# A change to a kernel

A Trainium2 kernel in raw Bass. Each change is traced through the code before it is run; then its result is given, and at the end why.

## The inputs

From the reference program:

~~~python
D_MODEL = 1024
BATCH = 1
SEQ = 1024
DEPTH = 1
DEC_BATCH = 8
DEC_SEQ = 8
PAST_LEN = 4096
PAGE_SIZE = 128
MLA_HEADS = 8
NOPE_DIM = 64
ROPE_DIM = 32
V_DIM = 64
Q_LORA = 384
KV_LORA = 256
MLA_WIDTH = MLA_HEADS * V_DIM
MLA_SCALE = (NOPE_DIM + ROPE_DIM) ** -0.5
ROPE_THETA = 10000.0
Q_BLOCK = 128
CONV_DIM = D_MODEL // 2
CONV_WIDTH = 3
MEM_LEN = 256
X_HEADS = 4
X_HEAD_DIM = 128
X_WIDTH = X_HEADS * X_HEAD_DIM
X_SCALE = X_HEAD_DIM ** -0.5
N_BRANCH = 3
NORM_EPS = 1e-6
DEEPNORM_ALPHA = (2 * DEPTH) ** 0.25
DEEPNORM_BETA = (8 * DEPTH) ** -0.25
NEG_INF = -1e30
SPLIT_SIZES = (Q_LORA, KV_LORA, ROPE_DIM, MLA_WIDTH,
               CONV_DIM, CONV_DIM, CONV_DIM, CONV_DIM,
               X_WIDTH, X_WIDTH, N_BRANCH * D_MODEL)
IN_COLS = int(sum(SPLIT_SIZES))
SPLIT_POINTS = tuple(int(v) for v in np.cumsum(SPLIT_SIZES)[:-1])
kernel_name = "hybrid_mla_shortconv_memxattn_step"
~~~

The reference program's inputs, by name, type and shape:

~~~text
x_prompt: float32 [1, 1024, 1024]
x_sample: float32 [8, 8, 1024]
mem_prompt: float32 [1, 256, 1024]
cache_ckv: float32 [1, 320, 128, 256]
cache_kr: float32 [1, 320, 128, 32]
cache_conv: float32 [1, 8, 2, 512]
cache_mem_k: float32 [1, 8, 256, 4, 128]
cache_mem_v: float32 [1, 8, 256, 4, 128]
page_table: int32 [8, 32]
w_in: float32 [1, 1024, 7328]
q_norm_g: float32 [1, 384]
kv_norm_g: float32 [1, 256]
w_uq: float32 [1, 384, 768]
w_uk: float32 [1, 256, 8, 64]
w_uv: float32 [1, 256, 8, 64]
conv_w: float32 [1, 3, 512]
w_mk: float32 [1, 1024, 512]
w_mv: float32 [1, 1024, 512]
w_p_mla: float32 [1, 512, 1024]
w_p_conv: float32 [1, 512, 1024]
w_p_x: float32 [1, 512, 1024]
w_o: float32 [1, 1024, 1024]
ln_g: float32 [1, 1024]
ln_b: float32 [1, 1024]
~~~

## The kernel

This version passes the check below. Parts that the changes do not touch are left out, as marked.

~~~python
from contextlib import ExitStack
import numpy as np
import concourse.bass as bass
from concourse import mybir
F32 = mybir.dt.float32
F32R = mybir.dt.float32r
I32 = mybir.dt.int32
ALU = mybir.AluOpType
ACT = mybir.ActivationFunctionType
AX = mybir.AxisListType.X
P = 128
BANK = 512
# ... lines 13 to 15 left out
SEQ, DECB, DECS, MEM = 1024, 8, 8, 256
CONV_W = 3
NS = DECB * DECS
T = SEQ + NS
NPT = SEQ // P
NT = NPT + 1
PAST, PAGE = 4096, 128
# ... lines 23 to 28 left out
MLAW, CONVD, XH, XD = H * VD, D // 2, 4, 128
# ... lines 30 to 51 left out
def rows(i):
    return P if i < NPT else NS
# ... lines 54 to 57 left out
        self.nc, self.at = nc, at
# ... lines 59 to 65 left out
def project_latents(nc, ps, a, k, at):
# ... lines 67 to 86 left out
    assert w_at + 4 * (2 * QT * H * QK + 4 * CT * H * VD) <= w_at + 8 * KT * LAT
# ... lines 88 to 104 left out
    assert k["qkv_at"] + 3 * size <= w_at + 8 * KT * LAT and k["w_end"] + size <= k["top"] - 4 * 3 * P
# ... lines 106 to 111 left out
    with ExitStack() as c:
# ... lines 113 to 128 left out
        block = c.enter_context(nc.Block())
        @block.sync
        def _(sp):
# ... lines 132 to 155 left out
            def x_dma(i):
                if i >= 2:
                    sp.wait_ge(turned, i - 1)
                src = a["x_prompt"][0, i * P:(i + 1) * P] if i < NPT else a["x_sample"].rearrange("b s d -> (b s) d")
# ... lines 160 to 324 left out
        def _(dve):
# ... lines 326 to 337 left out
            def make(n):
# ... lines 339 to 343 left out
                elif n < 4:
# ... lines 345 to 403 left out
            for tt, r in ((slice(0, NPT), P), (slice(NPT, NT), NS)):
# ... lines 405 to 409 left out
            dve.tensor_tensor(kr[:, 0:NPT], krt[:, 0:NPT], krs[:, 0:NPT], ALU.add)
            dve.tensor_tensor(kr[0:NS, NPT], krt[0:NS, NPT], krs[0:NS, NPT], ALU.add)
            make(NGR // 2 + 6)
            dve.wait_ge(normed, NT)
            dve.tensor_copy(k["cn"][:, :], tok[0:NS, NPT, QL:QL + KVL])
# ... lines 415 to 445 left out
def make_qkv(nc, ps, a, k, at, block):
    uqh, uql, kvh, kvl, kr, tok = k["uqh"], k["uql"], k["kvh"], k["kvl"], k["kr"], k["tok"]
    assert at <= k["qkv_at"] - 4 * (2 * QT * H * QK + 4 * CT * H * VD)
# ... lines 449 to 452 left out
    assert m.at <= k["high"]
# ... lines 454 to 460 left out
    assert m.at <= k["top"] - 4 * 3 * P
    order = [NPT] + list(range(NPT))
    LAST = NPT
    with ExitStack() as c:
# ... lines 465 to 483 left out
        def _(sp):
            sp.dma_start(a["new_ckv_p"][0, 0].rearrange("(t p) c -> p t c", p=P),
                         tok[:, 0:NPT, QL:QL + KVL]).then_inc(out, 16)
            sp.dma_start(a["new_ckv_s"][0].rearrange("b s c -> (b s) c"),
                         tok[0:NS, NPT, QL:QL + KVL]).then_inc(out, 16)
            sp.dma_start(a["new_kr_p"][0, 0].rearrange("(t p) c -> p t c", p=P), kr[:, 0:NPT, :]).then_inc(out, 16)
            sp.dma_start(a["new_kr_s"][0].rearrange("b s c -> (b s) c"), kr[0:NS, NPT, :]).then_inc(out, 16)
            sp.wait_ge(out, 64)
        @block.tensor
        def _(pe):
            def turn(p):
# ... lines 495 to 503 left out
                if i == NPT:
# ... lines 505 to 561 left out
        def _(act):
            def hi(p):
# ... lines 564 to 571 left out
                if i < NPT:
# ... lines 573 to 577 left out
            def keep_q(p):
# ... lines 579 to 581 left out
                for half in range(2):
                    cols = slice(half * 4 * QK, (half + 1) * 4 * QK)
                    last = nc.scalar.activation(k["q"][:, i, cols] if i < NPT else k["q_s"][:, cols],
# ... lines 585 to 618 left out
        def _(dve):
# ... lines 620 to 631 left out
            def rope(p):
# ... lines 633 to 637 left out
                qr = (k["q"][:, i, :] if i < NPT else k["q_s"][:, :]).rearrange("p (h n) -> p h n", n=QK)[:, :, NOPE:QK]
# ... lines 639 to 668 left out
def prompt_attention(nc, ps, a, k, at, block):
    m = Map(nc, k["y_at"])
    k["w_mk"] = m("p4_w_mk", [P, KT, XW])
    k["mem"] = Map(nc, k["top"])("p4_mem", [P, MEM // P, D])
    m = Map(nc, at)
    qh, ql, kh, kl = k["split"]
    PR, PT, LAG = 8, 4, 3
    QB = 2 * P
    pr = m("p3_pr", [P, PR, SEQ])
    pt = m("p3_pt", [P, PT, BANK])
    low = m("p3_low", [VD, 2, QB])
    nmax, tot, rec = m("p3_nmax", [P, PR]), m("p3_tot", [P, PR]), m("p3_rec", [P, PR])
    assert m.at <= k["split_at"]
    blocks = [(h, j) for h in range(H) for j in BLOCKS]
    NB = len(blocks)
# ... lines 684 to 689 stand in the diff
    PAIRS = [[((0, 0), (0, 1)), ((0, 2), (0, 3))], [((1, 0), (2, 0))], [((2, 1), (2, 2))], [((3, 0), (3, 1))]]
    def pairs(g):
        if not 0 <= g < NB:
            return []
        return [[("chunk", g - g % 4 + b, m) for b, m in pair] for pair in PAIRS[g % 4]]
    def chunks(g):
        return [item for pair in pairs(g) for item in pair]
    by_pe = lambda g: [item for item in turns(g) if item[2] < 2]
    ring = []
    for g in range(NB + LAG):
        ring += chunks(g - LAG)[:2] + by_pe(g) + chunks(g - LAG)[2:]
    place = {r: p for p, r in enumerate(ring)}
    chunk_no = {r: c for c, r in enumerate([r for r in ring if r[0] == "chunk"])}
# ... lines 703 to 707 left out
        both = [(2 * m, 0), (2 * m, 1), (2 * m + 1, 0), (2 * m + 1, 1)]
        return both if m < j else [both[0], both[1], both[3]]
    with ExitStack() as c:
# ... lines 711 to 713 left out
        scored, masked, maxed, exped, recd, normed = (sem("scored"), sem("masked"), sem("maxed"), sem("exped"),
# ... lines 715 to 718 left out
        def wait_out(eng, item):
            if item[0] == "turn":
                eng.wait_ge(lo_done, turn_no[item] + 1)
            else:
                eng.wait_ge((pt_act, pt_dve)[chunk_no[item] % 2], chunk_no[item] // 2 + 1)
# ... lines 724 to 741 left out
        def _(pe):
# ... lines 743 to 748 left out
                    i = (part % 2) * 4 + j
                    src = k["q"][:, i, n * QK:(n + 1) * QK]
                    last = pe.transpose(ps[0:QK, 4 + p % 2, j * P:(j + 1) * P], src, k["ident"][:, :])
                last.then_inc(turned, 1)
            def turn_probs(item):
                _, g, m = item
                p = place[item]
                wait_out(pe, ring[p - 2])
                if m == 0:
                    pe.wait_ge(normed, 2 * g + 2)
                for x, (kt, e) in enumerate(members(item)):
                    last = pe.transpose(ps[:, 4 + p % 2, x * P:(x + 1) * P],
                                        pr[:, (2 * g + e) % PR, kt * P:(kt + 1) * P], k["ident"][:, :])
# ... lines 762 to 774 stand in the diff
                q = slice(i * P, (i + 1) * P)
                for ck in range(i // 4 + 1):
                    k0, kn = ck * BANK, min(BANK, (i + 1) * P - ck * BANK)
                    for j, (x, w) in enumerate(((qh, kh), (qh, kl), (ql, kh))):
                        last = pe.matmul(ps[:, b + ck, 0:kn], x[:, s, q], w[:, s, k0:k0 + kn],
                                         start=(j == 0), stop=(j == 2))
                last.then_inc(scored, 1)
            def values(item):
                _, g, m = item
                h, j = blocks[g]
                c = chunk_no[item]
                wait_out(pe, item)
                if c == 0:
                    pe.wait_ge(k_kept, H)
                    pe.wait_ge(v_kept, NPT)
# ... lines 790 to 798 left out
            for g in range(NB + LAG):
# ... lines 800 to 805 left out
                if g == 0:
                    pe.wait_ge(k_kept, 6)
                    keys_product(pe, ps, k, 6)
                    pe.wait_ge(v_kept, NPT)
# ... lines 810 to 824 left out
        def _(act):
            def high(item):
                if item[2] < 2:
                    act.wait_ge(turned, place[item] + 1)
                else:
                    act.wait_ge(k_kept, H // 2 + item[1] // 2 + 1)
                if item[1] >= 2:
                    act.wait_ge(scored, (item[1] - 1) * NPT)
                src, hi, _ = turn_ends(item)
                nc.scalar.activation(hi, src, ACT.Copy).then_inc(hi_done, 1)
            def keep(item):
                c = chunk_no[item]
                act.wait_ge(turned, place[item] + 1)
                if c >= PT:
                    act.wait_ge(valued, c - PT + 1)
# ... lines 840 to 846 stand in the diff
                    act.wait_ge(recd, n - PR + 1)
                src = ps[:, b:b + n_chunks(n), :].rearrange("p b w -> p (b w)")
                nc.scalar.activation(pr[:, n % PR, 0:w], src[:, 0:w], ACT.Exp, bias=nmax[:, n % PR:n % PR + 1],
                                     accum_out=tot[:, n % PR:n % PR + 1]).then_inc(exped, 1)
            def keep_low(g):
                q0 = 0 if blocks[g][1] else P
                act.wait_ge(valued, chunk_no[("chunk", g, blocks[g][1])] + 1)
                if g >= 2:
                    act.wait_ge(y_done, g - 1)
                nc.scalar.activation(low[:, g % 2, q0:QB], ps[VD:2 * VD, 6 + g % 2, q0:QB], ACT.Copy).then_inc(low_done, 1)
            for g in range(NB + LAG + 1):
                mine = [item for item in chunks(g - LAG) if chunk_no[item] % 2 == 0]
                if 1 <= g <= NB:
                    exp(2 * g - 1)
# ... lines 861 to 863 left out
                for item in mine[:1]:
                    keep(item)
# ... lines 866 to 869 left out
                for item in mine[1:]:
                    keep(item)
                if g > LAG:
                    keep_low(g - LAG - 1)
        @block.vector
        def _(dve):
            def lower(item):
                dve.wait_ge(hi_done, turn_no[item] + 1)
                src, hi, lo = turn_ends(item)
                dve.tensor_tensor(lo, src, f32(hi), ALU.subtract).then_inc(lo_done, 1)
            def keep(item):
                c = chunk_no[item]
                dve.wait_ge(turned, place[item] + 1)
                if c >= PT:
                    dve.wait_ge(valued, c - PT + 1)
# ... lines 885 to 891 stand in the diff
                src = ps[:, b:b + n_chunks(n), :].rearrange("p b w -> p (b w)")
                dve.tensor_tensor(src[:, w - P:w], src[:, w - P:w], k["causal"][:, :], ALU.add).then_inc(masked, 1)
                dve.wait_ge(masked, n + 1)
                dve.tensor_reduce(nmax[:, n % PR:n % PR + 1], src[:, 0:w], AX, ALU.max, negate=True).then_inc(maxed, 1)
            def recip(n):
                dve.wait_ge(exped, n + 1)
                if n >= PR:
                    dve.wait_ge(normed, n - PR + 1)
                dve.reciprocal(rec[:, n % PR:n % PR + 1], tot[:, n % PR:n % PR + 1]).then_inc(recd, 1)
            def join(g):
                h, j = blocks[g]
                q0 = 0 if j else P
                out = k["y_mla"][(h % 2) * VD:(h % 2 + 1) * VD, h // 2, j * QB:(j + 1) * QB]
                if g == 0:
# ... lines 906 to 911 left out
            for g in range(NB + LAG + 1):
# ... lines 913 to 917 left out
                for item in mine[:1]:
                    keep(item)
# ... lines 920 to 925 left out
                for item in mine[1:]:
                    keep(item)
# ... lines 928 to 930 left out
        def _(pool):
            for n in range(NU):
                w = (units[n][1] + 1) * P
# ... lines 934 to 938 left out
S, LAG, AHEAD, NSC, IN_FLIGHT = 4, G, 6, G + 4, 4
# ... lines 940 to 942 left out
def decode_space(nc, k, at):
# ... lines 944 to 952 left out
    assert m.at <= e["end"]
# ... lines 954 to 997 left out
def cross_prompt(nc, ps, a, k, at, e, clear_old):
# ... lines 999 to 1009 left out
    assert m.at <= k["dec_at"]
# ... lines 1011 to 1013 left out
    assert m.at <= TOP - 4 * 2 * CT * H * VD
    KV_BANK, LAT_BANK, KT_BANK = ((7, 4), (5, 6)), (1, 2), (0, 3)
    units = [(4 * b + i, h) for b in range(NPT // 4) for h in range(XH) for i in range(4)]
    NU = len(units)
    k["y_x_rest"] = (*units[NU - 4], 5 + (NU // 4 - 1) % 2)
    with ExitStack() as c:
# ... lines 1020 to 1029 left out
        scored, maxed, exped, recd = sem("scored"), sem("maxed"), sem("exped"), sem("recd")
        normed, p_turned, pt_done = sem("normed"), sem("p_turned"), sem("pt_done")
        o_done, y_kept, q_stored = sem("o_done"), sem("y_kept"), sem("q_stored")
        block = c.enter_context(nc.Block())
# ... lines 1034 to 1056 left out
        def _(pe):
# ... lines 1058 to 1104 left out
            def scores(n):
                i, h = units[n]
                if n >= 3:
                    pe.wait_ge(exped, n - 2)
# ... lines 1109 to 1119 left out
            def values(f):
                _, h = units[4 * f]
# ... lines 1122 to 1124 left out
                if f >= 2:
                    pe.wait_ge(y_kept, f - 1)
# ... lines 1127 to 1129 left out
                last.then_inc(o_done, 1)
            for n in range(NU + 6):
                if n < NU:
                    scores(n)
                if 3 <= n < NU + 3:
# ... lines 1135 to 1138 left out
        def _(act):
# ... lines 1140 to 1157 left out
            def exp(n):
# ... lines 1159 to 1162 left out
                nc.scalar.activation(pr[:, n % PR, :], ps[:, n % 3, 0:MEM], ACT.Exp, bias=nmax[:, n % PR:n % PR + 1],
                                     accum_out=tot[:, n % PR:n % PR + 1]).then_inc(exped, 1)
            def keep_probs(pair):
                f = pair // 2
                act.wait_ge(p_turned, 2 * pair + 2)
                if f >= 2:
                    act.wait_ge(o_done, f - 1)
# ... lines 1170 to 1172 left out
            def keep_y(f):
                i, h = units[4 * f]
                act.wait_ge(o_done, f + 1)
                nc.scalar.activation(k["y_x"][:, h, i * P:i * P + BANK], ps[:, 5 + f % 2, :], ACT.Copy).then_inc(y_kept, 1)
            for n in range(NU + 6):
                if n < NU:
                    exp(n)
                if n >= 4 and n % 2 == 0 and n - 4 < NU:
                    keep_probs((n - 4) // 2)
                if n >= 11 and n % 4 == 3 and n // 4 - 2 < NU // 4 - 1:
                    keep_y(n // 4 - 2)
        @block.vector
        def _(dve):
# ... lines 1186 to 1230 left out
            for n in range(NU + 1):
                if n < NU:
                    dve.wait_ge(scored, n + 1)
                    if n >= PR:
                        dve.wait_ge(exped, n - PR + 1)
                    dve.tensor_reduce(nmax[:, n % PR:n % PR + 1], ps[:, n % 3, 0:MEM], AX, ALU.max,
                                      negate=True).then_inc(maxed, 1)
                if n:
                    q = (n - 1) % PR
                    dve.wait_ge(exped, n)
# ... lines 1241 to 1282 left out
def late_space(nc, k, e, at, dec_at):
# ... lines 1284 to 1286 left out
    assert m.at <= k["dec_at"]
    m = Map(nc, at)
    late["q"] = m("p6_q", [P, DECB, XH, P // XH])
    assert m.at <= at + 4 * (2 * NT * ROPE + CT * NS + NS + KVL) == dec_at
# ... lines 1291 to 1300 left out
    def x_free(blk, part):
        lo = x_at + X_AT[blk, part] * X_BLOCK
        size = 4 * ROWK * KVL
        assert e["raw_r_end"] <= lo and lo + X_BLOCK <= e["end"] + NAT * size
# ... lines 1305 to 1309 left out
def decode_attention(nc, ps, a, k, at, e, late, clear_old):
# ... lines 1311 to 1334 left out
    assert m.at <= k["kv_at"]
    with ExitStack() as c:
# ... lines 1337 to 1339 left out
        upper, shifted, low_max, maxed, exped = (sem("upper"), sem("shifted"), sem("low_max"), sem("maxed"),
                                                 sem("exped"))
# ... lines 1342 to 1348 left out
        block = c.enter_context(nc.Block())
# ... lines 1350 to 1374 left out
        def _(pe):
            def turn_side(j):
# ... lines 1377 to 1380 left out
                pe.wait_ge(exped, j * (G + 1) + 1)
# ... lines 1382 to 1384 left out
                if 0 < j < DECB - 1:
                    last = turn_out(j - 1)
                last.then_inc(side_turned, 1)
            def turn_out(b):
                pe.wait_ge(o_normed, b + 1)
                for t in range(CT):
                    last = pe.matmul(ps[:, SIDE, (1 + t) * R:(2 + t) * R], on[:, t * P:(t + 1) * P], pair_id[:, :],
                                     start=True, stop=True)
                return last
# ... lines 1394 to 1428 left out
            def turn_probs(p):
                pe.wait_ge(exped, p // G * (G + 1) + 3 + p % G)
# ... lines 1431 to 1455 left out
            for n in range(0, NG, S):
# ... lines 1457 to 1464 left out
                elif p > 0 and p % G == 0:
# ... lines 1466 to 1479 left out
            for p in range(NG - G, NG, 2):
# ... lines 1481 to 1483 left out
                if p == NG - G:
                    pe.wait_ge(side_kept, DECB)
                    turn_out(DECB - 2).then_inc(o_turned, 1)
            pe.wait_ge(o_placed, 1)
            turn_out(DECB - 1).then_inc(o_turned, 1)
# ... lines 1489 to 1498 left out
        def _(act):
# ... lines 1500 to 1513 left out
            def exps(b, g):
# ... lines 1515 to 1519 left out
                nc.scalar.activation(x, x, ACT.Exp, bias=nmax[0:r, b % 2:b % 2 + 1],
                                     accum_out=tots[0:r, b % 2, g + 1:g + 2]).then_inc(exped, 1)
# ... lines 1522 to 1547 left out
        def _(dve):
# ... lines 1549 to 1567 left out
            def keep_scores(n):
# ... lines 1569 to 1576 left out
                if g == G - 1:
# ... lines 1578 to 1591 left out
                    elif b >= 2:
                        dve.wait_ge(exped, (b - 1) * (G + 1))
# ... lines 1594 to 1601 left out
            def total(b):
                s = b % 2
                one = lambda x, lo, hi: x[lo:hi, s:s + 1]
                dve.wait_ge(exped, (b + 1) * (G + 1))
# ... lines 1606 to 1685 left out
NGRP, NPROD, NW, RAW, RST = 24, 7, 3, 3, 7
X_OF = (B11, T1, T2, B21, T3, B22, T4)
A11, S1, S2, A12, S3, S4, A22 = range(NPROD)
# ... lines 1689 to 1692 left out
def merge_space(nc, k, at, late):
# ... lines 1694 to 1710 left out
    assert m.at <= late["x_at"]
# ... lines 1712 to 1727 left out
def w_source(e, q):
# ... lines 1729 to 1735 left out
    return {A11: raw_half(e, 2 * g, 0), A12: raw_half(e, 2 * g + 1, 0), A22: raw_half(e, 2 * g + 1, 1)}[i]
def wait_raw(eng, e, n):
    eng.wait_ge(e["w_got"][n % RAW], 16 * (n // RAW + 1))
def wait_source(eng, e, q):
    if q >= NQ1:
        wait_raw(eng, e, RU1 + (q - NQ1) // 2)
        return
    g, i = divmod(q, NPROD)
    if i in (A11, A12, A22):
        wait_raw(eng, e, 2 * g + (i != A11))
    else:
        eng.wait_ge(e["s_done"], 4 * g + (S1, S2, S3, S4).index(i) + 1)
# ... lines 1748 to 1754 left out
def w_sum(dve, e, g, i):
# ... lines 1756 to 1763 left out
    elif i == S2:
# ... lines 1765 to 1768 left out
    elif i == S3:
        dve.wait_ge(e["w_lo"], NPROD * g + S1 + 1)
        dve.wait_ge(e["s_done"], 4 * g + 2)
        op = dve.tensor_tensor(first[:, :, :], raw_half(e, n, 0), raw_half(e, n, 1), ALU.subtract)
    else:
        dve.wait_ge(e["w_lo"], NPROD * g + S2 + 1)
        op = dve.tensor_tensor(second[:, :, :], raw_half(e, n + 1, 0), second[:, :, :], ALU.subtract)
    op.then_inc(e["s_done"], 1)
def wait_raw_free(sp, e, n):
    if n < RAW:
        return
    old = n - RAW
    if old < RU1:
        g = old // 2
        sp.wait_ge(e["s_done"], 4 * g + 3 + old % 2)
# ... lines 1784 to 1790 stand in the diff
    cc, ccT, cw = Map(nc, cc_at)("p6_cc", [2 * DECB, CONVD]), e["ccT"], e["cw"]
    groups = merge_groups()
    MT = MEM // P
    R = P // XH
    kv_late = m("p6_kv", [P, DECB - FIRST, 2, MT, XW])
    kT = m("p6_kT", [P, 2, XH, MEM])
    q = e["q"]
    pr = m("p6_pr", [P, 2, MEM])
    assert m.at <= e["cw_end"] - 4 * (4 * 2 * DECB + 16) and e["cw_end"] <= k["kv_at"] < e["x_at"] < cc_at
    m = Map(nc, k["small_at"])
    pt = m("p6_pt", [P, 2, MT, P])
    o = m("p6_o", [P, 2, XD])
    nmax, tot, rec = m("p6_nmax", [P, 2]), m("p6_tot", [P, 2]), m("p6_rec", [P, 2])
    assert m.at <= k["y_at"]
    def kv(b):
        if b < KV_EARLY:
            return e["kv"][:, b]
        return e["kv_mid"][:, b - KV_EARLY] if b < FIRST else kv_late[:, b - FIRST]
    with ExitStack() as c:
        sem = lambda n: k["sem"]("p6_" + n)
        kv_in = k["kv_early"] + [sem(f"kv_in{b}") for b in range(FIRST, DECB)]
        k_turned, kt_low, kt_high, scored, maxed, exped, recd = (
            sem("k_turned"), sem("kt_low"), sem("kt_high"), sem("scored"), sem("maxed"), sem("exped"), sem("recd"))
        p_turned, pt_done, o_done, o_kept, o_turned, y_kept = (sem("p_turned"), sem("pt_done"), sem("o_done"),
# ... lines 1815 to 1821 stand in the diff
                    stage(b)
        @block.sync
        def _(sp):
            for b in range(FIRST, DECB):
                load_mem(sp, a, kv(b), b, kv_in[b])
            sp.dma_start(cc[:, :], a["cache_conv"][0].rearrange("b k c -> (b k) c")).then_inc(got, 16)
            for w in range(CONV_W):
                sp.dma_start(cw[:, w, :], a["conv_w"][0, w].rearrange("(t p) -> p t", p=P),
                             allow_slow_non_contiguous=True).then_inc(got, 16)
            load_x(sp, k, e, B21, 1)
            load_x(sp, k, e, T3, 1)
            for n in range(2):
                sp.wait_ge(o_done, KV_EARLY + n + 1)
                load_raw(sp, a, e, groups, n)
# ... lines 1836 to 1838 left out
        def _(pe):
# ... lines 1840 to 1849 left out
            def scores(b):
                pe.wait_ge(kt_low, b + 1)
                pe.wait_ge(kt_high, b + 1)
                if b:
                    pe.wait_ge(exped, b)
# ... lines 1855 to 1858 left out
            def turn_probs(b):
                pe.wait_ge(exped, b + 1)
# ... lines 1861 to 1865 left out
            def values(b):
# ... lines 1867 to 1872 left out
                                         kv(b)[:, 1, j, h * XD:(h + 1) * XD], start=(j == 0), stop=(j == MT - 1),
                                         tile_position=(0, h * R))
                last.then_inc(o_done, 1)
            def turn_out(b):
                pe.wait_ge(o_kept, b + 1)
                if not b:
                    pe.wait_ge(y_copied, 1)
                if b:
                    pe.wait_ge(y_kept, b)
                pe.transpose(ps[:, 7, 0:P], o[:, b % 2, :], k["ident"][:, :]).then_inc(o_turned, 1)
            def turn_conv():
                pe.wait_ge(got, 16 * (1 + CONV_W))
                pe.wait_ge(kt_low, DECB - 1)
                for j in range(4):
# ... lines 1887 to 1896 stand in the diff
                act.wait_ge(k_turned, b + 1)
                if b >= 2:
                    act.wait_ge(scored, b - 1)
                nc.scalar.activation(kT[:, b % 2, 2:4, :].rearrange("p h w -> p (h w)"), ps[:, 2 * (b % 2) + 1, :],
                                     ACT.Copy).then_inc(kt_high, 1)
            def exps(b):
                act.wait_ge(maxed, b + 1)
                if b >= 2:
                    act.wait_ge(p_turned, b - 1)
                    act.wait_ge(recd, b - 1)
                nc.scalar.activation(pr[:, b % 2, :], ps[:, 4, 0:MEM], ACT.Exp, bias=nmax[:, b % 2:b % 2 + 1],
                                     accum_out=tot[:, b % 2:b % 2 + 1]).then_inc(exped, 1)
            def keep_probs(b):
                act.wait_ge(p_turned, b + 1)
                if b >= 2:
                    act.wait_ge(o_done, b - 1)
# ... lines 1913 to 1922 left out
            act.wait_ge(o_done, KV_EARLY + KV_MID)
            w_high(nc, act, e, 0)
            act.wait_ge(cc_turned, 1)
            nc.scalar.activation(ccT[:, :, :].rearrange("p j w -> p (j w)"), ps[:, 0, 0:8 * DECB], ACT.Copy
                                 ).then_inc(cc_kept, 1)
        @block.vector
        def _(dve):
# ... lines 1930 to 1935 left out
            def maxima(b):
                dve.wait_ge(scored, b + 1)
                if b >= 2:
                    dve.wait_ge(exped, b - 1)
                dve.tensor_reduce(nmax[:, b % 2:b % 2 + 1], ps[:, 4, 0:MEM], AX, ALU.max, negate=True
                                  ).then_inc(maxed, 1)
            def inverse(b):
                dve.wait_ge(exped, b + 1)
# ... lines 1944 to 1946 left out
            def normalise(b):
                dve.wait_ge(o_done, b + 1)
# ... lines 1949 to 1951 left out
                dve.tensor_scalar(o[:, b % 2, :], ps[:, 6, 0:XD], rec[:, b % 2:b % 2 + 1], None, ALU.mult
                                  ).then_inc(o_kept, 1)
            def keep_y(b):
                dve.wait_ge(o_turned, b + 1)
                src = ps[:, 7, 0:P].rearrange("p (h w) -> p h w", w=R)
                dve.tensor_copy(k["y_x"][:, :, SEQ + b * DECS:SEQ + (b + 1) * DECS], src[:, :, 0:DECS]).then_inc(y_kept, 1)
            for r in range(DECB + 4):
                in_step(((r, keys), (r - 1, maxima), (r - 3, normalise), (r - 2, inverse), (r - 4, keep_y)))
                if r in (5, 7):
                    split_low(dve, e, (r - 5) // 2)
                if r == DECB + 2:
                    dve.wait_ge(k_turned, FIRST + 1)
                    w_sum(dve, e, 0, S1)
# ... lines 1965 to 1971 stand in the diff
    temp = {0: e["s1"], 1: e["p5"], 2: e["u2"]}
    x_at = e["x_at"]
    block_at = lambda blk, part: x_at + X_AT[blk, part] * X_BLOCK
    slabs = lambda name, places, shape, dt=F32: [Map(nc, at)(f"{name}{n}", shape, dt) for n, at in enumerate(places)]
    mt = Map(nc, x_at)("p7_mt", [P, KT, T])
    mh = Map(nc, x_at)("p8_mh", [P, KT, T], F32R)
    assert x_at + 4 * KT * T == block_at(T2, 1) == block_at(B22, 0) + X_BLOCK
    set0 = [block_at(B11, 0) + 4 * T * z for z in range(8)]
    set1 = [block_at(B21, 0) + 4 * T * z for z in range(6)] + [block_at(T3, 1) + 4 * T * z for z in range(2)]
    uh = [slabs(f"p7_uh{z}_", at[:4], [P, T], F32R) for z, at in enumerate((set0, set1))]
    ul = [slabs(f"p7_ul{z}_", at[4:], [P, T], F32R) for z, at in enumerate((set0, set1))]
    ring_at = [block_at(T2, 0), block_at(T2, 0) + 4 * T, block_at(T2, 1), block_at(T2, 1) + 4 * T]
    ring = slabs("p7_ring", ring_at, [P, T])
# ... lines 1985 to 1987 left out
    assert slab_at[4] + 4 * T <= x_at
# ... lines 1989 to 1998 left out
    assert t.at <= set0[-1] + 4 * T
# ... lines 2000 to 2004 left out
    assert t.at <= k["y_at"]
# ... lines 2006 to 2012 left out
    STARTS = (A11, S1, A12)
# ... lines 2014 to 2028 left out
    with ExitStack() as c:
# ... lines 2030 to 2033 left out
        added = [sem("c11_kept"), sem("c22_kept"), sem("c12_kept")]
        c21_kept, sg_done, gate_done, used = sem("c21_kept"), sem("sg_done"), sem("gate_done"), sem("used")
        g_out = [sem(f"g_out{z}") for z in range(RST)]
        u_out = [sem("u_out0"), sem("u_out1")]
        conv_step, silu, cleared = sem("conv_step"), sem("silu"), sem("cleared")
        piece_done, freed, summed, zed = sem("piece_done"), sem("freed"), sem("summed"), sem("zed")
        ring_in, gy_in, u1_in = [sem(f"ring_in{z}") for z in range(4)], [sem(f"gy_in{d}") for d in range(4)], sem("u1_in")
        uh_done, ul_done, mh_done, ml_done = sem("uh_done"), sem("ul_done"), sem("mh_done"), sem("ml_done")
        oh_done, ol_done, raw_o_in = sem("oh_done"), sem("ol_done"), [sem("raw_o_in0"), sem("raw_o_in1")]
        ln_in, out_c, shifted = sem("ln_in"), k["stored"][2], sem("shifted")
        w_o_in, m_whole = sem("w_o_in"), sem("m_whole")
        r_in, out = [sem("r_in0"), sem("r_in1")], k["stored"][3:5]
        st_turned, st_kept = sem("st_turned"), sem("st_kept")
# ... lines 2047 to 2053 stand in the diff
            s = slot_of(g, o, second)
            if kinds[g] != "gate":
                if s >= RST:
                    eng.wait_ge(used, s - RST + 1)
            elif s < RST:
                eng.wait_ge(used, USED)
            else:
                eng.wait_ge(g_out[s % RST], 16 * (s // RST))
        def wait_gates(eng, places):
            for z in places:
                eng.wait_ge(g_out[z], 16 * sum(s % RST == z for s in range(4 * (NGRP - GATES))))
        def dest(g, o, second=0):
            tile, half = tile_half(o)
            if kinds[g] == "c":
                return cols(co[:, tile, :], half)
            return slots[:, slot_of(g, o, second) % RST]
        def wait_dest(eng, g, o):
            if kinds[g] == "c":
                if groups[g][2]:
                    eng.wait_ge(u_out[tile_half(o)[0]], 16)
            else:
                wait_slot(eng, g, o)
        @block.sync
        def _(sp):
# ... lines 2078 to 2099 left out
                        sp.wait_ge(freed, NP * (p - 3))
                    sp.dma_start(ring[p % 4][:, :], k["g_kept"][BRANCHES[bi], d]).then_inc(ring_in[p % 4], 16)
                    return
                if d >= 4:
                    sp.wait_ge(gy_in[d - 4], 16)
                if d >= 6:
                    sp.wait_ge(freed, NP * (2 * KT - 2 + d - 6 + 1))
                sp.dma_start(gy[d][:, :], k["g_kept"][BRANCHES[bi], d]).then_inc(gy_in[d % 4], 16)
            def load_w_o(t):
                if t < 2:
                    sp.wait_ge(freed, NP * (2 * KT - 3 + t))
                else:
                    sp.wait_ge(ol_done, t - 1)
                sp.dma_start(raw_o[t % 2][:, :], a["w_o"][0][t * P:(t + 1) * P]).then_inc(raw_o_in[t % 2], 16)
# ... lines 2114 to 2119 stand in the diff
                if g and groups[g - 1][:2] == ("z", 1):
                    store_u(g - 1, 0)
                    store_u(g - 1, 1)
                next_raw(2 * g + 4)
                if g >= GATES:
                    store_gate(g, 0)
                    store_gate(g, 1)
                    if g == NGRP - 1:
                        for p in range(4):
                            load_gate(p)
                    store_gate(g, 2)
                    store_gate(g, 3)
            next_raw(RU1 + 3)
            sp.wait_ge(ul_done, 4)
# ... lines 2134 to 2177 left out
                if i + 2 < NT:
                    r_dma(i + 2)
                sp.wait_ge(ready, i + 1)
                if i < NT - 1:
                    sp.dma_start(x_src(i, "y_p", "y_s"), hb[0:rows(i), i % 2, :]).then_inc(out[i % 2], 16)
            for part, half in two:
                sp.dma_start(x_src(NT - 1, "y_p", "y_s")[:, half], hb[part, (NT - 1) % 2, 0:BANK]
                             ).then_inc(out[(NT - 1) % 2], 16)
            sp.wait_ge(out_c, 32)
            sp.wait_ge(out[0], 16 * ((NT + 1) // 2 + 1))
            sp.wait_ge(out[1], 16 * (NT // 2))
        @block.tensor
        def _(pe):
# ... lines 2191 to 2196 stand in the diff
                        pe.wait_ge(e["x_in"][X_OF[i]], e["x_all"][X_OF[i]])
                if i == A11 and g >= 2:
                    pe.wait_ge(c21_kept, g - 1)
                elif i == S1 and g:
                    pe.wait_ge(added[2], g)
                elif i == S2:
                    pe.wait_ge(kept[0], g + 1)
                elif i == A12 and g:
                    pe.wait_ge(added[0], g)
                elif i == S3:
                    pe.wait_ge(kept[2], g + 1)
                elif i == S4:
                    pe.wait_ge(kept[1], g + 1)
                elif i == A22:
                    pe.wait_ge(added[1], g + 1)
                pe.wait_ge(w_hi, q + 1)
                pe.wait_ge(w_lo, q + 1)
                xh, xl = x[X_OF[i]]
                lo = banks(g, CHAIN[i]).start
                for z in range(2):
                    for t in range(KH):
                        for n, (part, v) in enumerate(((0, xh), (0, xl), (1, xh))):
                            last = pe.matmul(ps[:, lo + z, 0:PW], w[:, q % NW, part, t, :], v[:, t, z * PW:(z + 1) * PW],
                                             start=(i in STARTS and t == 0 and n == 0), stop=(t == KH - 1 and n == 2),
                                             skip_group_check=(i not in STARTS))
                last.then_inc(prod_done, 1)
# ... lines 2223 to 2228 stand in the diff
                pe.wait_ge(w_hi, q + 1)
                pe.wait_ge(w_lo, q + 1)
                for n, (t0, tn) in enumerate(PIECES):
                    g = NP * p + n
                    if g == 0:
                        pe.wait_ge(c21_kept, NGRP - 1)
                        pe.wait_ge(added[0], NGRP)
                    elif g == 4:
                        pe.wait_ge(added[2], NGRP)
                    elif g == 6:
                        pe.wait_ge(added[1], NGRP)
                        pe.wait_ge(c21_kept, NGRP)
                    elif g >= 8:
# ... lines 2242 to 2251 left out
            for i in range(NT):
# ... lines 2253 to 2255 left out
                elif i == 1:
# ... lines 2257 to 2262 left out
                if i == NT - 1:
# ... lines 2264 to 2269 left out
                    last.then_inc(o_done, 1)
# ... lines 2271 to 2282 left out
                last.then_inc(o_done, 1)
        @block.scalar
        def _(act):
            def keep(g, i):
# ... lines 2287 to 2303 left out
                func = ACT.Sigmoid if kinds[g] == "gate" else ACT.Copy
                nc.scalar.activation(dest(g, 3), sums(g, 0), func).then_inc(c21_kept, 1)
            def u_high(bi, j):
                if bi == 0:
                    act.wait_ge(prod_done, NQ1 - NPROD + S1 + 1)
                elif bi == 1:
                    act.wait_ge(prod_done, NQ1 - NPROD + S3 + 1)
                else:
                    act.wait_ge(u1_in, 64)
                    act.wait_ge(piece_done, NP * KT)
                if bi < 2:
                    act.wait_ge(used, USED)
                nc.scalar.activation(uh[bi % 2][j][:, :], u_src[bi][:, j, :], ACT.Copy).then_inc(uh_done, 1)
            def w_o_high(t):
# ... lines 2318 to 2323 stand in the diff
            for g in range(NGRP):
                for i in range(NPROD):
                    q = NPROD * g + i
                    act.wait_ge(prod_done, q + 1)
                    if i < 3:
                        keep(g, i)
                    elif i > 3:
                        sigmoid(g, i - 4)
                    if i == A22:
                        last_block(g)
                    w_high(nc, act, e, q + NW)
                    if g == 0 and i == 3:
                        split_high(nc, act, e, 3)
                    if g == NGRP - 1 and i in (2, 3):
# ... lines 2338 to 2343 left out
                    u_high(2, p - 9)
                if p >= 2 * KT:
                    d = p - 2 * KT
                    w_o_high(d)
                    act.wait_ge(zed, d + 1)
                    nc.scalar.activation(mh[:, d, :], stage[:, d % 2, :], ACT.Copy).then_inc(mh_done, 1)
                if p + NW < NJ:
                    act.wait_ge(piece_done, NP * (p + 1))
                    w_high(nc, act, e, NQ1 + p + NW)
            for i in range(NT):
                r = rows(i) if i < NT - 1 else P
                act.wait_ge(eps_in, i + 1)
                if i >= 2:
                    act.wait_ge(rstd, i - 1)
# ... lines 2358 to 2363 stand in the diff
        def _(dve):
            def add(g, o):
                chain, i, part = ((2, A12, 0), (0, S3, 1), (1, S4, 2))[o]
                dve.wait_ge(prod_done, NPROD * g + i + 1)
                dve.wait_ge(kept[part], g + 1)
                wait_dest(dve, g, o)
                dve.tensor_tensor(dest(g, o), sums(g, chain), temp[part][:, :, :], ALU.add).then_inc(added[o], 1)
            n_silu = [0]
            n_conv = [0]
            def finish(g, o):
                kind, br, j, _ = groups[g]
                tile, half = tile_half(o)
                if kind in ("c", "gate"):
                    return
# ... lines 2378 to 2393 left out
                elif kind == "b":
# ... lines 2395 to 2436 left out
                                  ).then_inc(ul_done, 1)
            def w_o_low(t):
                dve.wait_ge(oh_done, t + 1)
                if t == 0:
                    dve.wait_ge(ul_done, 12)
                dve.tensor_tensor(ol[t][:, :], raw_o[t % 2][:, :], f32(oh[t][:, :]), ALU.subtract).then_inc(ol_done, 1)
            def m_low(d):
                dve.wait_ge(mh_done, d + 1)
                dve.tensor_tensor(ml[d][:, :], stage[:, d % 2, :], f32(mh[:, d, :]), ALU.subtract).then_inc(ml_done, 1)
            def lower(q):
                if NW <= q < NQ:
                    dve.wait_ge(w_hi, q + 1)
                    if q == NW:
# ... lines 2450 to 2455 stand in the diff
            w_sum(dve, e, 0, S2)
            dve.wait_ge(cleared, 1)
            for g in range(NGRP):
                q = NPROD * g + NW
                if g:
                    finish(g - 1, 2)
                    lower(q + A22 - NPROD)
                    finish(g - 1, 3)
                w_sum(dve, e, g, S3)
                if g == 0:
                    split_low(dve, e, 2)
                if kinds[g] == "b":
                    convolve(g, 0)
                lower(q + A11)
# ... lines 2470 to 2477 left out
                lower(q + A12)
# ... lines 2479 to 2543 left out
            for i in range(NT):
# ... lines 2545 to 2552 left out
                dve.wait_ge(o_done, i + 1)
# ... lines 2554 to 2576 left out
def hybrid_step(nc, a):
    with ExitStack() as c:
        ps = c.enter_context(nc.psum_tensor("ps", [P, 8, BANK], F32))
        keep = Map(nc, (nc.sbuf_base + 63) // 32 * 32)
# ... lines 2581 to 2587 left out
        stored = [c.enter_context(nc.semaphore(f"stored{j}")) for j in range(5)]
        kv_early = [c.enter_context(nc.semaphore(f"kv_early{b}")) for b in range(KV_EARLY + KV_MID)]
        k = {"ident": keep("ident", [P, P]), "sem": sem, "stored": stored, "kv_early": kv_early}
# ... lines 2591 to 2596 left out
        small = keep.at
        k |= {"ssq": keep("ssq", [P, NT, 2]), "q_s": keep("q_s", [NS, H * QK]), "qx_s": keep("qx_s", [P, XH, NS])}
        k["small_at"] = small
        k["y_at"] = keep.at
        early = Map(nc, keep.at)
        k["y_x"], k["y_mla"] = keep("y_x", [P, XH, T]), keep("y_mla", [P, H // 2, T])
        k["tok"] = early("tok", [P, NT, LAT])
        k["low"] = early.at
        k["high"] = keep.at
        k["top"] = TOP - 4 * (QT * H * QK + 2 * CT * H * VD)
        attn = Map(nc, keep.at)
# ... lines 2608 to 2615 left out
        k["q"] = attn("q", [P, NPT, H * QK])
        k["kT"] = attn("kT", [P, H // 2, SEQ])
        k["gh"] = attn("gh", [P, CT, SEQ], F32R)
        k["v"] = attn("v", [P, NPT, H, VD])
        with nc.Block() as block:
            make_qkv(nc, ps, a, k, attn.at, block)
            prompt_attention(nc, ps, a, k, attn.at, block)
        old += sems
        k["dec_at"] = cross_at + 64 * 1024
        k["kv_at"], k["keys_at"] = decode_at + DEC_SPACE, decode_at
        k["q_rows_at"] = k["kv_at"] + 4 * KV_EARLY * 2 * (MEM // P) * XW
        early = decode_space(nc, k, k["dec_at"])
        before = len(sems)
        cross_prompt(nc, ps, a, k, cross_at, early, clear_old)
        old.clear()
        old += sems[before:]
# ... lines 2632 to 2639 stand in the diff
    pos[NPT, :NS] = np.tile(PAST + np.arange(DECS, dtype=np.float32), DECB)
    freq = np.float32(10000.0) ** (-np.arange(HALF, dtype=np.float32) * np.float32(2.0 / ROPE))
    ang = (pos[..., None] * freq[None, None, :]).astype(np.float32)
    cos, sin = np.cos(ang), np.sin(ang)
    cos = np.concatenate([cos, cos], -1).transpose(1, 0, 2)
    sin = np.concatenate([-sin, sin], -1).transpose(1, 0, 2)
    q = np.arange(P)
    causal = np.where(q[None, :] > q[:, None], NEG, 0.0)
    new = np.full((H, DECS, DECB, DECB, DECS), NEG)
    for b in range(DECB):
        for s in range(DECS):
            new[:, s, b, b, :s + 1] = 0.0
    new = new.reshape(H * DECS, DECB, NS)
    row_in = (np.arange(P) % RPP)[:, None]
# ... lines 2654 to 2676 left out
~~~

## The check

Each version is built for the chip and then run in the instruction-level simulator with its race detector on. The run must end, and the outputs must be finite and agree with the reference within bounds. A version can fail by a data race, a semaphore race, a deadlock, NaN or inf, wrong values, a read of memory that it has not written, or a refusal by the build. The simulator fills memory that was never written with NaN and refuses most reads of bytes that still belong to an earlier tile.

## Change 1, to the kernel above

~~~diff
--- before.py
+++ after.py
@@ -684,6 +684,10 @@
     units = [(h, 2 * j + e) for h, j in blocks for e in range(2)]
     NU = len(units)
     n_chunks = lambda n: units[n][1] // 4 + 1
+    BANKS = (0, 2, 0, 1, 2, 0, 2, 3)
+    bank_of = lambda n: BANKS[n % NPT]
+    after = lambda n: n - (2, 2, 2, 3, 3, 2, 2, 3)[n % NPT]
+    assert all(n_chunks(n) == 1 for n in range(NU) if n % NPT in (2, 3, 6, 7))
     def turns(g):
         h = g // 4 + 1
         return [("turn", h, part) for part in ((1,), (2, 3), (0,), ())[g % 4]] if g < NB and h < H else []
@@ -762,13 +766,13 @@
                 last.then_inc(turned, 1)
             def scores(n):
                 h, i = units[n]
-                s, b = h % 2, 2 * (n % 2)
+                s, b = h % 2, bank_of(n)
                 if h and n % NPT == 0:
                     pe.wait_ge(lo_done, 4 * h - 1)
                 elif h and n % NPT == 2:
                     pe.wait_ge(lo_done, 4 * h)
                 if n >= 2:
-                    pe.wait_ge(exped, n - 1)
+                    pe.wait_ge(exped, after(n) + 1)
                 elif n == 0:
                     pe.wait_ge(k["h_low"], len(HEAD_PARTS))
                     pe.wait_ge(k["first_low"], 2)
@@ -840,7 +844,7 @@
                 src, dst = chunk_ends(item)
                 nc.scalar.activation(dst, src, ACT.Copy).then_inc(pt_act, 1)
             def exp(n):
-                w, b = (units[n][1] + 1) * P, 2 * (n % 2)
+                w, b = (units[n][1] + 1) * P, bank_of(n)
                 act.wait_ge(maxed, n + 1)
                 if n >= PR:
                     act.wait_ge(turned, block_end[(n - PR) // 2])
@@ -885,7 +889,7 @@
                 src, dst = chunk_ends(item)
                 dve.tensor_copy(dst, src).then_inc(pt_dve, 1)
             def row_max(n):
-                w, b = (units[n][1] + 1) * P, 2 * (n % 2)
+                w, b = (units[n][1] + 1) * P, bank_of(n)
                 dve.wait_ge(scored, n + 1)
                 if n >= PR:
                     dve.wait_ge(exped, n - PR + 1)
@@ -1784,7 +1788,7 @@
         sp.wait_ge(e["w_lo"], NPROD * g + (A22 if old % 2 else A11) + 1)
     else:
         sp.wait_ge(e["w_lo"], NQ1 + 2 * (old - RU1) + 2)
-def cross_decode(nc, ps, a, k, at, e):
+def cross_decode(nc, ps, a, k, at, e, block):
     m = Map(nc, e["kv_rest"])
     FIRST = KV_EARLY + KV_MID
     cc_at = e["x_at"] + 2 * X_BLOCK - 4 * CONVD
@@ -1815,7 +1819,7 @@
                                                                sem("o_kept"), sem("o_turned"), sem("y_kept"))
         got = sem("got")
         cc_turned, cc_kept, y_copied = sem("cc_turned"), sem("cc_kept"), sem("y_copied")
-        block = c.enter_context(nc.Block())
+        e["cross_out"], e["cross_conv"], e["cross_y"] = o_done, cc_kept, y_kept
         def in_step(stages):
             for b, stage in stages:
                 if 0 <= b < DECB:
@@ -1887,10 +1891,11 @@
                     last = pe.transpose(ps[:, 0, j * 2 * DECB:(j + 1) * 2 * DECB], cc[:, j * P:(j + 1) * P],
                                         k["ident"][0:2 * DECB, 0:2 * DECB])
                 last.then_inc(cc_turned, 1)
-            for r in range(DECB + 4):
+            for r in range(DECB + 3):
                 in_step(((r, turn), (r - 1, scores), (r - 2, turn_probs), (r - 3, values), (r - 4, turn_out)))
                 if r == DECB + 1:
                     turn_conv()
+            e["last_out"] = lambda: turn_out(DECB - 1)
         @block.scalar
         def _(act):
             def keys(b):
@@ -1965,7 +1970,7 @@
         @block.gpsimd
         def _(pool):
             w_low(nc, pool, e, 0)
-def merge(nc, ps, a, k, e):
+def merge(nc, ps, a, k, e, block):
     groups = merge_groups()
     x, w, wr, slots, co, pp, pd = e["x"], e["w"], e["wr"], e["slots"], e["co"], e["pp"], e["pd"]
     ccT, cw, st = e["ccT"], e["cw"], e["st"]
@@ -2047,7 +2052,11 @@
         o_done, h_done, stat, var, eps_in, root, rstd, scaled, ready = (
             sem("o_done"), sem("h_done"), sem("stat"), sem("var"), sem("eps_in"), sem("root"), sem("rstd"),
             sem("scaled"), sem("ready"))
-        block = c.enter_context(nc.Block())
+        cross_out, cross_conv, cross_y = e["cross_out"], e["cross_conv"], e["cross_y"]
+        def wait_cross(eng):
+            eng.wait_ge(cross_out, DECB)
+            eng.wait_ge(cross_conv, 1)
+            eng.wait_ge(cross_y, DECB)
         def x_src(i, p, s):
             return a[p][0, i * P:(i + 1) * P] if i < NPT else a[s].rearrange("b s d -> (b s) d")
         def wait_slot(eng, g, o, second=0):
@@ -2114,6 +2123,7 @@
             def next_raw(n):
                 wait_raw_free(sp, e, n)
                 load_raw(sp, a, e, groups, n)
+            wait_cross(sp)
             next_raw(2)
             for g in range(NGRP):
                 next_raw(2 * g + 3)
@@ -2191,6 +2201,10 @@
             def product(g, i):
                 q = NPROD * g + i
                 if g == 0:
+                    if i == A11:
+                        pe.wait_ge(cross_conv, 1)
+                    elif i == A12:
+                        pe.wait_ge(cross_y, DECB)
                     if X_OF[i] in T_ORDER:
                         pe.wait_ge(e["t_low"], T_ORDER.index(X_OF[i]) + 1)
                     else:
@@ -2223,6 +2237,8 @@
             for g in range(NGRP):
                 for i in range(NPROD):
                     product(g, i)
+                    if g == 0 and i == A11:
+                        e["last_out"]()
             for p in range(NJ):
                 bi = p // KT
                 q = NQ1 + p
@@ -2318,6 +2334,7 @@
                 act.wait_ge(raw_o_in[t % 2], 16 * (t // 2 + 1))
                 act.wait_ge(piece_done, 2 * NP * KT)
                 nc.scalar.activation(oh[t][:, :], raw_o[t % 2][:, :], ACT.Copy).then_inc(oh_done, 1)
+            wait_cross(act)
             w_high(nc, act, e, 1)
             w_high(nc, act, e, 2)
             split_high(nc, act, e, 2)
@@ -2358,6 +2375,7 @@
                 nc.scalar.activation(rt[0:r, i % 2:i % 2 + 1], ve[0:r, i % 2:i % 2 + 1], ACT.Sqrt).then_inc(root, 1)
         @block.gpsimd
         def _(pool):
+            wait_cross(pool)
             for q in range(1, NW):
                 w_low(nc, pool, e, q)
         @block.vector
@@ -2450,6 +2468,7 @@
                         dve.wait_ge(w_lo, NW)
                     dve.tensor_tensor(w[:, q % NW, 1], w_source(e, q), f32(w[:, q % NW, 0]), ALU.subtract
                                       ).then_inc(w_lo, 1)
+            wait_cross(dve)
             for z in range(2):
                 last = dve.memset(pp[z][:, 0:2], 0.0)
             last.then_inc(cleared, 1)
@@ -2632,8 +2651,9 @@
         late = late_space(nc, k, early, keep.at, decode_at)
         decode_attention(nc, ps, a, k, decode_at, early, late, clear_old)
         shared = merge_space(nc, k, keep.at, late)
-        cross_decode(nc, ps, a, k, keep.at, shared)
-        merge(nc, ps, a, k, shared)
+        with nc.Block() as block:
+            cross_decode(nc, ps, a, k, keep.at, shared, block)
+            merge(nc, ps, a, k, shared, block)
 def tables():
     pos = np.zeros((NT, P), np.float32)
     pos[:NPT] = np.arange(SEQ, dtype=np.float32).reshape(NPT, P)
~~~

### Trace

1. Hunks in order.
 - Attention setup: adds `BANKS`, `bank_of`, `after` and an assert on chunk counts.
 - `scores(n)`: PSUM start bank, and the `exped` threshold.
 - `exp(n)` and `row_max(n)`: read bank `bank_of(n)`.
 - `wait_raw_free` context, `cross_decode` signature: takes `block`.
 - Cross block creation dropped; `o_done`, `cc_kept`, `y_kept` exported through `e`.
 - Cross PE loop: `DECB + 4` becomes `DECB + 3`, `e["last_out"]` added (bank 7, `o`).
 - `merge` signature and block dropped; `wait_cross` defined.
 - `wait_cross` on SP, ACT, Pool and DVE; two waits in `product` for g 0; `e["last_out"]()` after product (0, A11).
 - `hybrid_step`: one Block around both phases.

2. Unit shapes. `PAIRS` gives block 0 chunks m 0..3, block 1 only m 0, block 2 m 0..2, block 3 m 0..1. With `("chunk", g, blocks[g][1])` as a block's last chunk, the j order is 3, 0, 2, 1. Units modulo 8 have i = 6, 7, 0, 1, 4, 5, 2, 3. `n_chunks` is 2, 2, 1, 1, 2, 2, 1, 1. The assert on residues 2, 3, 6, 7 holds.

3. Banks by residue: 0 takes {0,1}; 1 {2,3}; 2 {0}; 3 {1}; 4 {2,3}; 5 {0,1}; 6 {2}; 7 {3}. Is every former reader covered by `exped >= after(n) + 1`?
 - n=2: after 0, wait 1; bank 0 was unit 0. n=3: wait 1; bank 1 was unit 0.
 - n=4: after 1, wait 2; banks 2,3 were unit 1. n=5: after 3, wait 4; banks 0,1 were units 2 and 3.
 - n=6: after 4, wait 5; bank 2 was unit 4. n=7: after 4; bank 3 was unit 4.
 - n=8: after 6, wait 7; banks 0,1 were unit 5. n=9: after 7, wait 8; banks 2,3 were units 6 and 7.
 - n=63 (residue 7): after 60, wait 61; bank 3 was unit 60.

 ACT increments `exped` once per unit, in order, and `exp(n)` waits `maxed >= n + 1`. So the DVE mask and maximum of that unit are over as well. Closed.

4. Do the readers agree with the writer? All three use `bank_of(n)`. For n=3, w is 256, `src` is bank 1 alone, and the mask touches columns 128..255, written by the matmul with kn 256. For n=5, w is 768 over banks 0 and 1: chunk 1 has kn 256. Nothing unwritten is read.

5. Does the looser wait uncover another buffer? `row_max` still waits `exped >= n - PR + 1` for `nmax`, `exp` still waits `turned` and `recd`, and `turn_probs` waits `normed`. Head operands: `high` waits `scored >= (item[1] - 1) * NPT`, unchanged, and `scores` keeps both `lo_done` waits. Thresholds only became smaller or stayed (n-2 instead of n-1 for residues 3, 4, 7), so no new cycle. The bank of `keys_product(pe, ps, k, 6)` is left out; units 0 and 1 covered banks 0..3 before and still do.

6. A shared Block. `make_qkv` and `prompt_attention` already put two functions each for SP, PE, ACT and DVE in one block, with the first's code ahead of the second's. `ExitStack` in `cross_decode` held the block; its semaphores come from `k["sem"]`, so closing the stack takes none from the merge.

7. The shortened PE loop. r = 11 would run r-4 = 7, `turn_out(7)`; r-3 is 8, outside `0 <= b < DECB`. Only `turn_out(7)` moves. `turn_conv` at r = 9 stays. DVE keeps `DECB + 4`, so `keep_y(7)` waits `o_turned >= 8`, which now arrives from the merge's PE code.

8. Can that form a cycle? SP, ACT, Pool and DVE stop at `cross_y >= 8`. PE must pass product (0, A11) first.
 - It needs `cross_conv >= 1`: ACT copies after `turn_conv`, in the cross part.
 - It needs `w_hi >= 1`: `w_high(nc, act, e, 0)` is in the cross part, before the `cc_turned` wait, and raw 0 comes from the cross SP loop, `for n in range(2)`.
 - It needs `w_lo >= 1`: Pool's `w_low(nc, pool, e, 0)` in the cross part.
 - It needs B11 in place. The merge's printed SP loop has only raw loads and stores behind `wait_cross`, so B11 is not loaded there; the B11 load itself is in left-out lines.
 - DVE reaches `keep_y(7)` after `w_sum(dve, e, 0, S1)`, which needs `k_turned` and the raw tiles, all cross work.

 Then `last_out` waits `o_kept >= 8` and `y_kept >= 7`, both made by cross DVE code. No cycle.

9. PSUM of product (0, A11), the one product that can run before `cross_y` is 8. `banks` is left out. The joint phase gives a hint: piece 0 waits for `c21_kept` at NGRP - 1 and `added[0]`, piece 4 for `added[2]`, piece 6 for `added[1]` and the last `c21_kept`. If pieces walk the banks in order, chain 0 of even groups lies in banks 0..3, chain 1 in 4 and 5, chain 0 of odd groups in 6 and 7. The added `cross_conv` wait fits: bank 0 is what `turn_conv` fills and ACT reads. Other readers of banks 0..3 are the key copies, and `scores(7)` waited `kt_low >= 8` and `kt_high >= 8` on PE. Bank 4 was read by `exps`, earlier on ACT than the `cc_kept` copy. Only banks 6 and 7 would clash, with `normalise(7)` and `keep_y`; no printed line places A11 there.

10. Product (0, S1), which has no new wait. It needs `w_hi >= 2`, and `w_high(nc, act, e, 1)` stands behind `wait_cross(act)`. So S1 starts after `y_kept` is 8 whatever its banks are. The A12 wait is redundant with that. `last_out` writes bank 7 with a transpose; per the Trainium skill's PSUM page, clearing of written bits stays within the bank and quadrants written, so A11's open sums in another bank are untouched.

11. SBUF reuse. Merge's SBUF writers on SP, ACT, Pool and DVE are all behind `wait_cross`; they include SP raw tile 2 and later, ACT w slots 1 and 2, Pool low parts, DVE `pp`.
 - `kv` was last read by `values(7)`: `cross_out >= 8`.
 - `cc` and `cw`: `turn_conv` waits `got >= 64`, then `cc_kept`.
 - `pr`, `pt`, `kT`, `rec`, `nmax`: read before `o_done` 8 or `o_kept` 8, and `y_kept` 8 follows `last_out`, which waited for `o_kept` 8.
 - `o` slot 1 is read by `last_out` itself, and `y_kept` 8 follows it.

 PE products write PSUM only. `ccT` readers are behind `cross_conv`; `y_x` readers behind `cross_y`.

12. Work unfinished at the old barrier: Pool's slot 0 low part is guarded by `w_lo >= 1`, the S1 sum by `s_done` in `wait_source`, x loads by `x_in`. The DVE `lower(NW)` waits `w_lo >= NW` before DVE takes over incrementing from Pool, so those increments do not mix. The exported semaphores have one incrementing engine each and are not cleared in printed code.

13. Weighing. No printed line yields a fault. The riskiest new access is product (0, A11) writing PSUM while DVE may still read banks 6 and 7; `pe.wait_ge(cross_conv, 1)` with the `kt_low`/`kt_high` waits closes it for banks 0..5, and the piece waits point to banks 0..3. The second is `last_out` inside the merge, closed by step 8. The forecast is a pass, with residual risk of a data race in A11's banks.

Verdict before the run: it passes the check (chance of passing: 84 in 100).

### Result

The version passed the check.

## Why change 1 passed

A near version failed with a data race:

~~~text
PsumBankConflict: PSUM bank conflict (core 0): PE WRITE(ps) and the earlier Activation READ(ps) both use PSUM bank 0, partitions 0-31, and nothing orders them: the earlier instruction is Activation instruction #520 and engine PE is only synchronized with Activation instructions through #519.
Prior Instruction I-9193 : ACT Activation wait:S[p6_cc_turned]>=1 out=[dt.float32@p7_ccT_8790_set:[[64, 128], [1, 64]]] in=[dt.float32@ps_set:[[4096, 128], [1, 64]], 0, 1, 0] func=ActivationFunctionType.Copy  update:S[p6_cc_kept]++1
[cut]
~~~

From that version to this one:

~~~diff
--- before.py
+++ after.py
@@ -1892,8 +1892,9 @@
                                         k["ident"][0:2 * DECB, 0:2 * DECB])
                 last.then_inc(cc_turned, 1)
-            for r in range(DECB + 4):
+            for r in range(DECB + 3):
                 in_step(((r, turn), (r - 1, scores), (r - 2, turn_probs), (r - 3, values), (r - 4, turn_out)))
                 if r == DECB + 1:
                     turn_conv()
+            e["last_out"] = lambda: turn_out(DECB - 1)
         @block.scalar
         def _(act):
@@ -2201,4 +2202,8 @@
                 q = NPROD * g + i
                 if g == 0:
+                    if i == A11:
+                        pe.wait_ge(cross_conv, 1)
+                    elif i == A12:
+                        pe.wait_ge(cross_y, DECB)
                     if X_OF[i] in T_ORDER:
                         pe.wait_ge(e["t_low"], T_ORDER.index(X_OF[i]) + 1)
@@ -2233,4 +2238,6 @@
                 for i in range(NPROD):
                     product(g, i)
+                    if g == 0 and i == A11:
+                        e["last_out"]()
             for p in range(NJ):
                 bi = p // KT
~~~

The easiest place to break is product (0, `A11`), the first product PE issues once the block boundary between the two phases is gone. Its other visible waits, `w_hi`, `w_lo` and `x_in`, are not the completion of ACT's copy of the turned convolution rows. ACT issues `w_high(nc, act, e, 0)` before that copy.

The near version shows the gap. ACT instruction #520, the copy that waits for `p6_cc_turned` and increments `p6_cc_kept`, reads bank 0, while PE writes bank 0 and is synchronized with Activation only through #519. The message does not print the PE instruction; it is likely the `A11` matmul. The rule, from the message and from the Trainium skill's PSUM page, is that two engines may not use one bank and quadrant unordered.

Here `pe.wait_ge(cross_conv, 1)` stands before that product, and `cross_conv` is `cc_kept`, raised by the copy itself. Later products are behind `w_hi`, whose next increment follows `wait_cross(act)`; `pe.wait_ge(cross_y, DECB)` before `A12` adds nothing to that. Moving `turn_out(DECB - 1)` behind `A11` makes no cycle, because `A11` waits for nothing that follows it. In attention, `after(n)` names the last earlier reader of the reused banks or, for residue 0, the unit after it, and ACT exponentiates in unit order.

On a chip. No chip run of this version is shown, and a pass in the simulator leaves that open.

The trace in hindsight. The forecast was right. Step 9 decided it, with step 10: it tied the `cross_conv` wait to the copy out of bank 0. One phrase in step 8 is false: the merge's SP loop "has only raw loads and stores"; it also calls `load_gate(p)` for four values of p. B11 is still not loaded there, so the argument stands. The thresholds in step 3 recount correctly. Step 2 inferred the order 3, 0, 2, 1 from `PAIRS`, since `BLOCKS` is left out. Step 9 guessed the banks of `A11` from the piece waits, since `banks` is left out; the near message on bank 0 supports this as likely. Its cover for bank 5 also rests on left-out lines. The pass settles, for the simulator, its doubt about banks 6 and 7.

To carry over. When two phases are merged into one block, check the first matmul of the second phase against the last reads, by other engines, of the PSUM banks it writes, and look for a wait on the semaphore those reads raise.
